# A change to a kernel

A Trainium2 kernel in raw Bass. Each change is traced through the code before it is run; then its result is given, and at the end why.

## The inputs

From the reference program:

~~~python
D_MODEL = 1024
BATCH = 1
SEQ = 512
DEPTH = 2
GRID_W = 64
CTX_LEN = 256
N_MIXERS = 2
N_A_LAYERS = (DEPTH + N_MIXERS - 1) // N_MIXERS
N_B_LAYERS = DEPTH // N_MIXERS
D_RNN = D_MODEL
CONV_W = 4
LRU_BLOCKS = 8
LRU_BLOCK = D_RNN // LRU_BLOCKS
LRU_C = 8.0
MLA_HEADS = 16
QK_NOPE = 64
QK_ROPE = 32
QK_DIM = QK_NOPE + QK_ROPE
V_DIM = 64
Q_LORA = 384
KV_LORA = 256
ROPE_FREQS = QK_ROPE // 4
ROPE_BASE = 10000.0
Q_BLOCK = 128
ATTN_SCALE = QK_DIM ** -0.5
N_EXPERTS = 16
D_EXPERT = 1024
CAPACITY_FACTOR = 2
EPS = 1e-6
kernel_name = "hybrid_rglru_mla_ecmoe_dit"
_drawn_inputs = setup_inputs
def setup_inputs(seed: int = 0) -> dict:
    key = jax.random.key(seed)
    ks = jax.random.split(key, 32)
    f32 = jnp.float32
    nrm = lambda k, shape, s: jax.random.normal(k, shape, f32) * s
    a0 = jax.random.uniform(ks[12], (N_A_LAYERS, 2, D_RNN), f32, 0.9, 0.999)
    return {
        "x": nrm(ks[0], (BATCH, SEQ, D_MODEL), 1.0),
        "c": nrm(ks[1], (BATCH, D_MODEL), 1.0),
        "ctx": nrm(ks[2], (BATCH, CTX_LEN, D_MODEL), 1.0),
        "c_ctx": nrm(ks[3], (D_MODEL,), 1.0),
        "ada_w": nrm(ks[4], (DEPTH, D_MODEL, 6 * D_MODEL), 0.5 * D_MODEL ** -0.5),
        "ada_b": nrm(ks[5], (DEPTH, 6 * D_MODEL), 0.01),
        "norm_mix": 1.0 + nrm(ks[6], (DEPTH, D_MODEL), 0.01),
        "norm_ffn": 1.0 + nrm(ks[7], (DEPTH, D_MODEL), 0.01),
        "norm_final": 1.0 + nrm(ks[8], (D_MODEL,), 0.01),
        "lru_w_in": nrm(ks[9], (N_A_LAYERS, D_MODEL, 2 * D_RNN), D_MODEL ** -0.5),
        "lru_conv_w": nrm(ks[10], (N_A_LAYERS, CONV_W, D_RNN), CONV_W ** -0.5),
        "lru_conv_b": nrm(ks[11], (N_A_LAYERS, D_RNN), 0.01),
        "lru_gate_w": nrm(ks[13], (N_A_LAYERS, 2, 2, LRU_BLOCKS, LRU_BLOCK, LRU_BLOCK), LRU_BLOCK ** -0.5),
        "lru_gate_b": nrm(ks[14], (N_A_LAYERS, 2, 2, D_RNN), 0.01),
        "lru_lambda": jnp.log(a0) - jnp.log1p(-a0),
        "lru_w_out": nrm(ks[15], (N_A_LAYERS, D_RNN, D_MODEL), D_RNN ** -0.5),
        "mla_w_in": nrm(ks[16], (N_B_LAYERS, D_MODEL, Q_LORA + KV_LORA + QK_ROPE), D_MODEL ** -0.5),
        "mla_q_norm": 1.0 + nrm(ks[17], (N_B_LAYERS, Q_LORA), 0.01),
        "mla_kv_norm": 1.0 + nrm(ks[18], (N_B_LAYERS, KV_LORA), 0.01),
        "mla_w_uq": nrm(ks[19], (N_B_LAYERS, Q_LORA, MLA_HEADS * QK_DIM), Q_LORA ** -0.5),
        "mla_w_ukv": nrm(ks[20], (N_B_LAYERS, KV_LORA, MLA_HEADS * (QK_NOPE + V_DIM)), KV_LORA ** -0.5),
        "mla_w_o": nrm(ks[21], (N_B_LAYERS, MLA_HEADS * V_DIM, D_MODEL), (MLA_HEADS * V_DIM) ** -0.5),
        "moe_router": nrm(ks[22], (DEPTH, D_MODEL, N_EXPERTS), D_MODEL ** -0.5),
        "moe_w_up": nrm(ks[23], (DEPTH, N_EXPERTS, D_MODEL, 2 * D_EXPERT), D_MODEL ** -0.5),
        "moe_w_down": nrm(ks[24], (DEPTH, N_EXPERTS, D_EXPERT, D_MODEL), D_EXPERT ** -0.5),
    }
def setup_inputs(seed=0):
    import zlib
    import numpy as np
    out = dict(_drawn_inputs(seed))
    spreads = {}
    factors = {'ctx': 2.748,
     'ada_b': 3.467,
     'norm_mix': 8.0,
     'norm_ffn': 8.0,
     'norm_final': 36.629,
     'lru_conv_b': 5.348,
     'lru_gate_b': 8.0,
     'mla_q_norm': 22.359,
     'mla_kv_norm': 24.216}
    for name, (base, spread) in spreads.items():
        noise = np.random.default_rng([zlib.crc32(name.encode()), seed]).standard_normal(out[name].shape)
        drawn = base * np.exp(spread * noise) if base else spread * noise
        out[name] = __import__('jax').numpy.asarray(drawn.astype(out[name].dtype))
    for name, factor in factors.items():
        out[name] = (out[name] * factor).astype(out[name].dtype)
    return out
~~~

## The kernel

This version passes the check below. Parts that the changes do not touch are left out, as marked.

~~~python
from contextlib import ExitStack
import numpy as np
import concourse.bass as bass
from concourse import mybir
ALU = mybir.AluOpType
ACT = mybir.ActivationFunctionType
F32 = mybir.dt.float32
F32R = mybir.dt.float32r
U32 = mybir.dt.uint32
AX_X = mybir.AxisListType.X
P = 128
RING = 8
BANK = 512
# ... lines 14 to 17 left out
class Chain:
    def __init__(self, eng, sem):
        self.eng, self.sem, self.n = eng, sem, 0
    def step(self, ins):
        self.n = self.n + 1
        ins.then_inc(self.sem, 1)
        self.eng.wait_ge(self.sem, self.n)
def build(nc, x, c, ctx, c_ctx, ada_w, ada_b, norm_mix, norm_ffn, norm_final, lru_w_in, lru_conv_w, lru_conv_b,
          lru_gate_w, lru_gate_b, lru_lambda, lru_w_out, mla_w_in, mla_q_norm, mla_kv_norm, mla_w_uq, mla_w_ukv,
          mla_w_o, moe_router, moe_w_up, moe_w_down, rope, out):
    TL, D = x.shape[1], x.shape[2]
    TC = ctx.shape[1]
    T = TL + TC
    KD = D // P
    TLT, TT = TL // P, T // P
    L, E = moe_router.shape[0], moe_router.shape[2]
    F = moe_w_down.shape[2]
    CAPL, CAPC = 2 * TL // E, 2 * TC // E
    CAP = [CAPL + CAPC, CAPL]
    FFT = [TT, TLT]
    QL, KVL = mla_q_norm.shape[1], mla_kv_norm.shape[1]
    ROPE = mla_w_in.shape[2] - QL - KVL
    H = 16
    NOPE = mla_w_uq.shape[2] // H - ROPE
    QK = NOPE + ROPE
    VD = mla_w_ukv.shape[2] // H - NOPE
    HG = 4
    NG = H // HG
    LAG = 3
    KQ, KKV = QL // P, KVL // P
# ... lines 48 to 57 left out
    NCH = 21
    EARLY = (14, 15, 16, 17, 18, 19, 20)
    chunks, slot_loads, slot_turns = [], [0] * NCH, [0] * NCH
    place = {}
    def chunk(name, slot):
        place[name] = (slot, slot_loads[slot] + 1, slot_turns[slot] + 1)
# ... lines 64 to 102 left out
        if name is not None and name not in place:
# ... lines 104 to 152 left out
    with ExitStack() as es:
        def sb(name, shape, dt=F32, st=es):
            return st.enter_context(nc.sbuf_tensor("sb_" + name, shape, dt))
        def sem(name):
            return es.enter_context(nc.semaphore(name))
        wide = es.enter_context(nc.psum_tensor("wide", [P, 4, BANK], F32))
        duo = es.enter_context(nc.psum_tensor("duo", [P, 2, BANK], F32))
# ... lines 160 to 200 left out
        st, (areaH, areaL, areaY, units, gmix, _) = phase(
            ("areaH", [P, 8, T], F32), ("areaL", [P, 8, T], F32), ("areaY", [P, 8, T], F32), ("units", [P, 13, T], F32),
            ("gmix", [P, 2, D], F32), ("keepw", [P, 2, D], F32))
        st.close()
        st, (hT_hi, hT_lo, _, _, w_hi0, w_lo0) = phase(
            ("hT_hi", [P, KD, T], F32R), ("hT_lo", [P, KD, T], F32R), ("keepY", [P, 8, T], F32), ("keepu", [P, 13, T], F32),
            ("w_hi0", [P, 2, KD, P], F32R), ("w_lo0", [P, 2, KD, P], F32R))
        st.close()
        st, (_, _, wo_a, Y_lo, _, wo_b, _, _, wo_c) = phase(
            ("out_x", [P, TT, D], F32), ("out_hT", [P, KD, 3 * P], F32), ("wo_a", [P, 3, D], F32R), ("Y_lo", [P, 8, T], F32R),
            ("out_xn", [P, TT, D], F32), ("wo_b", [P, 3, D], F32R), ("out_gap", [P, T], F32), ("out_gmix", [P, 2, D], F32),
            ("wo_c", [P, 2, D], F32R))
        st.close()
        st, (_, OT_hi, _, wo1_a, _, OT_lo, _, wo1_b) = phase(
            ("keep_x", [P, TLT, D], F32), ("OT_hi", [P, 2, KD, P], F32R), ("keep_gmix1", [P, D], F32), ("wo1_a", [P, 3, D], F32R),
            ("keep_rope", [P, P + 4 * TLT * FQ + 8 * HG * FQ], F32), ("OT_lo", [P, KD, TL], F32R), ("keep_xn3", [P, TLT - 1, D], F32),
            ("wo1_b", [P, 1, D], F32R))
# ... lines 218 to 220 left out
        st, (_, ckv_lo, cq_lo_b) = phase(("keep_xl", [P, TLT, D], F32), ("ckv_lo", [P, TT, KKV, P], F32R), ("cq_lo_b", [P, 4, P], F32R))
# ... lines 222 to 224 left out
        cqT, ckvT, _, ropes, rtmp = [sb(n, s, d, mla_keep) for n, s, d in (
# ... lines 226 to 233 left out
        sub, (OT, q_hi, q_lo, k_hi, k_lo, V, qtok, prob, PT, asum, uq_hi, kv_hi, cq_lo_a) = phase(
            ("OT", [P, KD, TL], F32), ("q_hi", [P, HG, TL], F32R), ("q_lo", [P, HG, TL], F32R),
            ("k_hi", [P, HG, T], F32R), ("k_lo", [P, HG, T], F32R),
            ("V", [P, TT, HG, VD], F32), ("qtok", [P, 2, HG, P], F32),
            ("prob", [P, LAG, T], F32), ("PT", [P, 2, 2, TT, P], F32), ("asum", [P, 3, 8], F32),
            ("uq_hi", [P, KQ, HG * QK], F32R), ("kv_hi", [P, KKV, 2, HG, VD], F32R), ("cq_lo_a", [P, 8, P], F32R))
        sub.close()
        sub, (_, xn3, hT3) = phase(("OTkeep", [P, KD, TL], F32), ("xn3", [P, TLT, D], F32), ("hT3", [P, KD, 3 * P], F32))
# ... lines 242 to 251 left out
        st, (_, gffn1) = phase(("keep_ring_x", [P, 9728 + (NCH - RING) * 2048], F32), ("gffn1", [P, D], F32))
        st.close()
        st, (_, ye1, ye_hi, pick, place_of, xg1, xT1, hid1) = phase(
            ("keep_x1", [P, TLT, D], F32), ("ye1", [P, D], F32), ("ye_hi", [P, D], F32R), ("pick", [P, TL], F32R),
            ("place_of", [P, TL], F32), ("xg1", [P, D], F32), ("xT1", [P, KD, P], F32), ("hid1", [P, BANK], F32))
        st.close()
        st, (_, nf) = phase(("keep_xg1", [P, 7 * D], F32), ("nf", [P, D], F32))
        st.close()
        st, (_, ye_lo) = phase(("keep_x1l", [P, TLT, D], F32), ("ye_lo", [P, D], F32R))
# ... lines 261 to 266 left out
        used = [sem(f"used{s}") for s in range(NCH)]
        s_const, s_parA, s_parB, s_router = [sem(n) for n in ("s_const", "s_parA", "s_parB", "s_router")]
# ... lines 269 to 275 left out
        s_hhi, s_hlo, s_whi, s_wlo = [sem(n) for n in ("s_hhi", "s_hlo", "s_whi", "s_wlo")]
# ... lines 277 to 301 left out
        s_mz, s_mzs, s_cqn, s_cqtr, s_cqT, s_qhi, s_khi = [sem(n) for n in (
            "s_mz", "s_mzs", "s_cqn", "s_cqtr", "s_cqT", "s_qhi", "s_khi")]
        s_q, s_qtok, s_qtr, s_qT, s_kv, s_krt, s_krl, s_kT = [sem(n) for n in (
            "s_q", "s_qtok", "s_qtr", "s_qT", "s_kv", "s_krt", "s_krl", "s_kT")]
        s_S, s_max, s_exp, s_pn, s_ptr, s_PTd, s_PTa, s_av, s_OT, s_rs = [sem(n) for n in (
            "s_S", "s_max", "s_exp", "s_pn", "s_ptr", "s_PTd", "s_PTa", "s_av", "s_OT", "s_rs")]
        s_krr, s_vp, s_V = sem("s_krr"), sem("s_vp"), sem("s_V")
        s_fin, s_out = sem("s_fin"), sem("s_out")
        s_dve, s_act = sem("s_dve"), sem("s_act")
        s_dloop = sem("s_dloop")
# ... lines 312 to 338 left out
        def out_w(lay, k):
            name = ("w_o" if lay else "lru_out", k // 2)
            half = slice((k % 2) * D, (k % 2 + 1) * D)
# ... lines 342 to 353 left out
        def key_job(j):
            part, pair = divmod(j, 2)
# ... lines 356 to 359 left out
        GW0, GW = 4 * KD, KQ + KKV
# ... lines 361 to 368 left out
        def turn_angles(eng, dst, src, n, t, done=None):
            x1 = src.rearrange("p n (a h f) -> p n a h f", a=2, h=2)[:, :, :, 0, :]
            x2 = src.rearrange("p n (a h f) -> p n a h f", a=2, h=2)[:, :, :, 1, :]
            o1 = dst.rearrange("p n (a h f) -> p n a h f", a=2, h=2)[:, :, :, 0, :]
            o2 = dst.rearrange("p n (a h f) -> p n a h f", a=2, h=2)[:, :, :, 1, :]
            cos, sin = [ropes[:, t, i, :].rearrange("p (a f) -> p a f", a=2).unsqueeze(1).to_broadcast([P, n, 2, FQ]) for i in range(2)]
            tmp = [rtmp[:, j, 0:n * 2 * FQ].rearrange("p (n a f) -> p n a f", n=n, a=2) for j in range(4)]
            for j, (a_, b_) in enumerate(((x1, cos), (x2, sin), (x1, sin), (x2, cos))):
                ins = eng.tensor_tensor(tmp[j], a_, b_, ALU.mult)
                if done:
                    ins.then_inc(done, 1)
            return ins, [(o1, tmp[0], tmp[1], ALU.subtract), (o2, tmp[2], tmp[3], ALU.add)]
        def mla_lhs(t):
            tile = slice(t * P, (t + 1) * P)
            return hT2[:, :, tile], hT2_hi[:, t, :].rearrange("p (k n) -> p k n", k=KD), hT2_lo[:, :, tile]
        MLA_W0, MLA_L0 = 3 * KD, KD + TT
        def cq_lo(k, t):
            at = t * KQ + k
            return cq_lo_a[:, at, :] if at < 8 else cq_lo_b[:, at - 8, :]
        def uq_w(g, k):
            slot, cols_ = place["uq", k][0], slice(g * HG * QK, (g + 1) * HG * QK)
            return ring[:, slot, cols_], uq_hi[:, k, :], ring_r[:, slot, cols_]
        def kv_w(g, k, part):
            cols_ = slice(g * BANK, (g + 1) * BANK)
            slot = place["ukv", k][0]
            at = slice(NOPE * part, NOPE * part + NOPE)
            w = ring[:, slot, cols_].rearrange("p (h n) -> p h n", h=HG)[:, :, at]
            if part == 1:
                return w, kv_hi[:, k, 1, :, :], ring_r[:, slot, cols_].rearrange("p (h n) -> p h n", h=HG)[:, :, at]
            return w, kv_hi[:, k, 0, :, :], (k_wlo0, k_wlo1)[k][:].rearrange("p (h n) -> p h n", h=HG)
        def mod_bank(i):
            return duo[:, 1, :] if i <= 3 else wide[:, 1, :] if i == 4 else wide[:, 3, :]
        def in_banks(p):
# ... lines 402 to 407 stand in the diff
            return turned[:, 0, :], turned[:, 1, :], duo[:, 0, :]
        def unit(u):
            (pair, t), hh = divmod(u // 2, TLT), u % 2
            return 2 * pair + hh, t, pair, hh
        def in_weights(p):
            return ring_at(in_name(p)).rearrange("p (k n) -> p k n", k=KD)[:, :, (blocks[p][1] % 2) * P:(blocks[p][1] % 2 + 1) * P]
        def seg(a, i):
            return a[:, 0:TL] if i == 0 else a[:, TL:T]
        block = es.enter_context(nc.Block())
        @block.sync
        def _(sp):
# ... lines 419 to 427 left out
            def load(name, slot, before):
                if before >= 1:
                    sp.wait_ge(used[slot], before)
# ... lines 431 to 505 left out
        def _(pe):
            mm = nc.tensor.matmul
# ... lines 508 to 518 left out
            def ada_chunk(i, k, *owed):
# ... lines 520 to 529 left out
                ins.then_inc(used[place[("ada", i, k)][0]], 1)
# ... lines 531 to 550 left out
            pe.wait_ge(s_parB, 96)
# ... lines 552 to 571 left out
            def first_blocks(last):
                done = [last]
                for k in range(KD):
                    pe.wait_ge(s_hlo, k + 1)
                    for p in range(2):
                        if k == 0:
                            pe.wait_ge(s_wlo, p + 1)
# ... lines 579 to 581 left out
            def in_project(p, *done):
# ... lines 583 to 588 left out
                pe.wait_ge(s_wlo, p + 1)
# ... lines 590 to 592 left out
            def gates(n, d):
# ... lines 594 to 607 left out
                mm(i_lat, w[:, KD + n, :], seg(xc, 0), start=True, stop=True).then_inc(s_gmm, 1)
# ... lines 609 to 627 left out
            def out_project(lay, s, names):
                n_t = FFT[lay]
                pe.wait_ge(s_router, 16 * L)
                def first_two():
# ... lines 632 to 644 left out
                    for t in range(2):
                        for k in range(KD):
                            if t == 0:
                                pe.wait_ge(s_wlo, W0[lay] + k + 1)
# ... lines 649 to 652 left out
                def product(t, k0, k1):
# ... lines 654 to 658 left out
                    for k in range(k0, k1):
                        _, w_hi, w_lo = out_w(lay, k)
# ... lines 661 to 664 left out
                        if t == n_t - 1 and k % 2 and k < KD - 1:
                            ins.then_inc(used[place[names[k // 2]][0]], 1)
# ... lines 667 to 678 left out
                def turn_logits(t):
# ... lines 680 to 682 left out
                    turn(duo[:, 1, 0:P], logit_parts[:]).then_inc(s_logt, 1)
# ... lines 684 to 690 left out
                else:
                    pe.wait_ge(s_OT, 2 * NG + 2)
# ... lines 693 to 748 left out
            def experts(lay):
# ... lines 750 to 760 left out
                def add_rows(p, t, halves=(0, 1)):
                    if t == 0 and halves[0] == 0:
                        pe.wait_ge(s_ylo, p + 1)
                    for n in halves:
# ... lines 765 to 767 left out
                        half = slice(n * BANK, (n + 1) * BANK)
                        mm(wide[:, 2 + n, :], pick[:, t * P:(t + 1) * P], ye_hi[:, half], start=True, stop=False)
                        mm(wide[:, 2 + n, :], pick[:, t * P:(t + 1) * P], ye_lo[:, half], start=False, stop=True).then_inc(s_acc, 1)
                def up(e, first):
# ... lines 772 to 775 left out
                    for group in range(0, KD, KD):
                        for k in range(group, group + KD):
# ... lines 778 to 784 left out
                            if lay == 1:
                                ins.then_inc(used[place["up", lay, e, k][0]], 1)
# ... lines 787 to 789 left out
                        if lay == 0:
                            for k in range(group, group + KD):
# ... lines 792 to 795 left out
                                ins.then_inc(used[place["up", lay, e, k][0]], 1)
# ... lines 797 to 815 left out
                def down(e):
# ... lines 817 to 822 left out
                    for h in range(2):
                        for c in (2 * h, 2 * h + 1):
# ... lines 825 to 830 left out
                            if lay == 1:
                                ins.then_inc(used[place["down", lay, e, c][0]], 1)
                                if e >= 2 and e % 2 == 0 and e < E - 2:
                                    add_rows(e // 2 - 1, c)
                    if lay == 0:
                        for c in range(4):
# ... lines 837 to 842 left out
                            ins.then_inc(used[place["down", lay, e, c][0]], 1)
# ... lines 844 to 862 left out
                if lay == 1:
                    add_last_rows()
            pe.wait_ge(s_sig, 2 * KD)
            idle_products(duo[:, 0, :], 20)
            out_project(0, 1, [("lru_out", j) for j in range(4)])
            turn_choice(0)
            experts(0)
            for k in range(KD):
# ... lines 871 to 876 stand in the diff
            idle_products(duo[:, 0, :], 7)
            for step in range(TT + 1):
                if step < TT:
                    t = step
                    if t >= 2:
                        pe.wait_ge(s_cqn, t - 1)
                    else:
                        pe.wait_ge(s_ye[0], E + 1)
# ... lines 885 to 888 left out
                    for k in range(KD):
                        if t == 0:
                            pe.wait_ge(s_wlo, MLA_W0 + k + 1)
                        _, w_hi, w_lo = mla_w(k)
                        for i, (lhs, w) in enumerate(((lhs_hi, w_hi), (lhs_lo, w_hi), (lhs_hi, w_lo))):
                            edge = dict(start=k == 0 and i == 0, stop=k == KD - 1 and i == 2)
                            if t < TLT:
                                mm(wide[:, b, 0:QL], lhs[:, k, :], w[:, 0:QL], **edge)
                            ins = mm(wide[:, b + 1, 0:MZ - QL], lhs[:, k, :], w[:, QL:MZ], **edge)
                        if t == TT - 1 and k in (2, 5):
                            ins.then_inc(used[place[("mla_in", k // 3)][0]], 1)
# ... lines 900 to 902 left out
                if step >= 1:
                    t = step - 1
                    pe.wait_ge(s_cqn, t + 1)
                    if step == TT - 2:
                        idle_products(wide[:, 2, :], 10)
                    if t >= 1:
                        pe.wait_ge(s_cqT, t)
                    for k in range(KQ if t < TLT else 0):
                        turn(duo[:, 0, k * P:(k + 1) * P], cqn[:, t % 2, k * P:(k + 1) * P])
                    for k in range(KKV):
                        ins = turn(duo[:, 1, k * P:(k + 1) * P], cqn[:, t % 2, QL + k * P:QL + (k + 1) * P])
# ... lines 914 to 923 stand in the diff
                    pe.wait_ge(*((s_kT, g * 4 + (j + 1)) if j else (s_OT, g * 2 + 2)))
                    if j == 0:
                        pe.wait_ge(s_wlo, GW0 + GW * (g + 1))
                    pair, cols_, n = key_job(j)
                    out = duo[:, 1, 0:n]
                    for k in range(KKV):
                        w_hi = kv_hi[:, k, 0, 2 * pair:2 * pair + 2, :].rearrange("p h n -> p (h n)")
                        w_lo = (k_wlo0, k_wlo1)[k][:, 2 * pair * NOPE:(2 * pair + 2) * NOPE]
                        c_hi, c_lo = ckvT[:, k, cols_], ckv_lo[:, cols_.start // P:cols_.stop // P, k, :]
                        ins = mm(out, w_hi, c_hi, start=k == 0, stop=False)
                        if g == NG - 1 and j == TLT - 2 and k == 0:
                            ins.then_inc(used[place["uq", KQ - 1][0]], 1)
                        mm(out, w_lo, c_hi, start=False, stop=False)
                        ins = mm(out.rearrange("p (t n) -> p t n", n=P), w_hi, c_lo, start=False, stop=k == KKV - 1)
                    ins.then_inc(s_kv, 1)
                def v_project(t):
                    if t == 3:
                        pe.wait_ge(s_kT, g * 4 + 5)
                    if t >= 4:
                        pe.wait_ge(s_V, g * 6 + (t - 1))
                    out = v_bank(t).rearrange("p (h n) -> p h n", h=HG)
                    for k in range(KKV):
                        _, w_hi, w_lo = kv_w(g, k, 1)
                        c_hi, c_lo = ckvT[:, k, t * P:(t + 1) * P], ckv_lo[:, t, k, :]
                        for i, (c, w) in enumerate(((c_hi, w_hi), (c_lo, w_hi), (c_hi, w_lo))):
                            ins = mm(out, c, w, start=k == 0 and i == 0, stop=k == KKV - 1 and i == 2)
# ... lines 950 to 971 stand in the diff
                    if t >= 2:
                        pe.wait_ge(s_qT, g * 4 + t)
# ... lines 974 to 984 stand in the diff
                    turn_queries(t)
                v_project(1)
                k_project(TLT - 1)
                pe.wait_ge(s_krl, 3)
                def scores(u):
                    h, t, _, _ = unit(u)
                    if h == 0:
                        pe.wait_ge(s_qT, g * 4 + (t + 2))
                    if u == 0:
                        pe.wait_ge(s_kT, g * 4 + 4)
                    if u == 1:
                        pe.wait_ge(s_V, g * 6 + 2)
                    if u == 2 * TLT:
                        pe.wait_ge(s_krl, 4)
                    pe.wait_ge(s_exp, g * 16 + (u + 1))
                    b = 2 * (u % 2)
                    for n, (q, k_) in enumerate(((q_hi, k_hi), (q_hi, k_lo), (q_lo, k_hi))):
                        q, edge = q[:, h, t * P:(t + 1) * P], dict(start=n == 0, stop=n == 2)
                        ins = mm(wide[:, b, :], q, k_[:, h, 0:TL], **edge)
                        if g == NG - 1 and u == TT - 2 and n == 0:
                            ins.then_inc(used[place["ukv", KKV - 1][0]], 1)
                        ins = mm(wide[:, b + 1, 0:TC], q, k_[:, h, TL:T], **edge)
                    ins.then_inc(s_S, 1)
                def turn_probs(u):
                    pe.wait_ge(s_pn, g * 16 + (u + 1))
                    pe.wait_ge(s_PTa, g * 16 + (u + 1))
# ... lines 1011 to 1013 left out
                    pe.wait_ge(s_PTd, g * 16 + (u + 1))
# ... lines 1015 to 1017 left out
                def values(w):
                    pe.wait_ge(s_PTa, g * 16 + (2 * w + 3))
                    pe.wait_ge(s_PTd, g * 16 + (2 * w + 3))
                    if w == 0:
                        pe.wait_ge(s_V, g * 6 + 6)
                    _, t, pair, _ = unit(2 * w)
# ... lines 1024 to 1047 left out
        def _(act):
# ... lines 1049 to 1073 left out
            def plain(t):
                act.wait_ge(s_xtr, 2 * t + 1)
                fn(areaL[:, 0:4, t * P:(t + 1) * P], turned[:, 0, :].rearrange("p (k n) -> p k n", k=4), ACT.Copy).then_inc(s_hTa, 1)
# ... lines 1077 to 1081 left out
            def in_hi(p):
# ... lines 1083 to 1086 left out
                fn(w_hi0[:, p % 2], in_weights(p), ACT.Copy).then_inc(s_whi, 1)
# ... lines 1088 to 1153 left out
            def out_weights_hi(lay, *ks):
                for k in ks:
# ... lines 1156 to 1158 left out
                    if lay and 3 <= k < 7:
                        j = (k - 3) // 2
                        act.wait_ge(used[WO_SLOTS[j]], place["uq", 1 + j][2])
                    fn(hi, w, ACT.Copy).then_inc(s_whi, 1)
            def out_lhs_hi(lay, t):
# ... lines 1164 to 1166 left out
                fn(hi, x_, ACT.Copy).then_inc(s_hhi, 1)
# ... lines 1168 to 1170 left out
            def norm_and_logits(lay):
# ... lines 1172 to 1179 left out
                for t in range(2):
                    x_, hi, _ = out_lhs(lay, t)
                    fn(hi[:, EARLY_K[lay]:KD, :], x_[:, EARLY_K[lay]:KD, :], ACT.Copy).then_inc(s_hhi, 1)
                out_weights_hi(lay, *range(early_w, KD))
                def logits_out(t):
# ... lines 1185 to 1187 left out
                    fn(logit_parts[:], duo[:, 0, 0:P], ACT.Copy).then_inc(s_logc, 1)
# ... lines 1189 to 1219 left out
            def experts(lay):
                M = CAP[lay]
                done = lay * E
                def silu(e):
                    slot, _, n = place["up", lay, e, KD - 1]
                    act.wait_ge(used[slot], n)
# ... lines 1226 to 1229 left out
                def hidden(e):
# ... lines 1231 to 1234 left out
                    fn(hidnT[lay][:], banks[:, 0, :].rearrange("p (k m) -> p k m", k=4), ACT.Copy).then_inc(s_hidT, 1)
                def output_rows(e):
                    slot, _, n = place["down", lay, e, 3]
                    act.wait_ge(used[slot], n)
# ... lines 1239 to 1246 left out
                    fn(yd[CAPL:M, :], both[3 * CAPC:4 * CAPC, :], ACT.Copy).then_inc(s_yhi, 1)
                def rows_hi(p):
                    act.wait_ge(s_ye[1], 4 * p + 4)
                    fn(ye_hi[:], ye1[:], ACT.Copy).then_inc(s_yhi, 1)
# ... lines 1251 to 1273 left out
            for k in range(KD):
# ... lines 1275 to 1277 left out
                fn(hi, w, ACT.Copy).then_inc(s_whi, 1)
            def mla_rows(t):
# ... lines 1280 to 1283 left out
                fn(hi, h, ACT.Copy).then_inc(s_hhi, 1)
            def query_weights_hi(g, k):
# ... lines 1286 to 1288 left out
                else:
                    act.wait_ge(s_q, g * 4)
                w, hi, _ = uq_w(g, k)
                fn(hi, w, ACT.Copy).then_inc(s_whi, 1)
# ... lines 1293 to 1302 left out
            def latent_hi(t):
# ... lines 1304 to 1307 left out
                for k in range(KKV):
                    ins = fn(ckvT[:, k, tile], duo[:, 1, k * P:(k + 1) * P], ACT.Identity, scale=pB[:, B_KVN + k:B_KVN + k + 1])
# ... lines 1310 to 1314 left out
            for t in range(TT):
# ... lines 1316 to 1324 left out
                fn(mx[:, 3, t:t + 1], mx[:, 1, t:t + 1], ACT.Sqrt, bias=eps[:, 0:1], scale=1.0 / KVL).then_inc(s_mzs, 1)
                if t + 3 < TT:
                    squares(2, t + 3)
                if t + 2 < TT:
                    mla_rows(t + 2)
                if t >= 1:
                    latent_hi(t - 1)
                if 1 <= t <= KQ:
                    query_weights_hi(0, t - 1)
                if t == KQ + 1:
# ... lines 1335 to 1352 stand in the diff
                    fn(q_hi[:, :, t * P:(t + 1) * P], turned[:, t % 2, :].rearrange("p (h n) -> p h n", h=HG),
                       ACT.Copy, scale=SCALE).then_inc(s_qhi, 1)
                    if t + 1 < TLT:
                        query_front(g, t + 1)
                    pair, cols_, n = key_job(t)
                    act.wait_ge(s_kv, g * 4 + (t + 1))
# ... lines 1359 to 1364 stand in the diff
                        rows_ = slice(NOPE, P) if h == 0 else slice(0, NOPE)
                        ins = fn(k_lo[rows_, 2 + h, :], k_lo[rows_, h, :].bitcast(F32), ACT.Copy)
                    ins.then_inc(s_krl, 1)
                for u in range(HG * TLT + LAG):
                    if u >= LAG:
                        w, hh = divmod(u - LAG, 2)
                        act.wait_ge(s_ptr, g * 32 + (2 * (u - LAG) + 1))
                        if hh == 0 and w >= 2:
                            act.wait_ge(s_av, g * 8 + (w - 1))
                        fn(PT[:, w % 2, hh, 0:4, :], turned[:, 0, :].rearrange("p (k n) -> p k n", k=4),
                           ACT.Copy).then_inc(s_PTa, 1)
                    if u < HG * TLT:
# ... lines 1377 to 1380 left out
                        fn(prob[:, u % LAG, :], wide[:, b:b + 2, :].rearrange("p a n -> p (a n)")[:, 0:T], ACT.Exp,
                           bias=asum[:, 0, u % 4:u % 4 + 1], accum_out=asum[:, 1, u % 4:u % 4 + 1]).then_inc(s_exp, 1)
                    if g < NG - 1 and 5 <= u < 5 + KQ:
                        query_weights_hi(g + 1, u - 5)
                    if g < NG - 1 and 5 + KQ <= u < 5 + KQ + KKV:
                        key_value_weights_hi(g + 1, u - 5 - KQ)
                if g < NG - 1:
# ... lines 1388 to 1406 left out
        def _(dve):
# ... lines 1408 to 1410 left out
            def mark(s_, n):
                v.memset(marks[:, marked[0]:marked[0] + 1], 1.0).then_inc(s_, n)
                marked[0] += 1
# ... lines 1414 to 1425 left out
            def ada_read(i):
                name = ("ada", i, KD - 1)
                dve.wait_ge(used[place[name][0]], place[name][2])
# ... lines 1429 to 1469 left out
            e_, s_, s2, acc = lam[:, 1, :], lam[:, 5, :], lam[:, 6, :], lam[:, 7, :]
# ... lines 1471 to 1483 left out
            def in_lo(p):
                dve.wait_ge(s_whi, p + 1)
                v.tensor_tensor(w_lo0[:, p % 2], in_weights(p), w_hi0[:, p % 2].bitcast(F32), ALU.subtract).then_inc(s_wlo, 1)
# ... lines 1487 to 1551 left out
            def out_weights_lo(lay, *ks):
                for k in ks:
                    w, hi, lo = out_w(lay, k)
                    dve.wait_ge(s_whi, W0[lay] + k + 1)
                    v.tensor_tensor(lo, w, hi.bitcast(F32), ALU.subtract).then_inc(s_wlo, 1)
# ... lines 1557 to 1578 left out
            def added(i, t, n, bank):
                half = slice(n * BANK, (n + 1) * BANK)
                dve.wait_ge(s_acc, i + 1)
                v.tensor_tensor(x_b[:, t, half], x_b[:, t, half], wide[:, bank, :], ALU.add).then_inc(s_added, 1)
# ... lines 1583 to 1655 left out
            def experts(lay):
# ... lines 1657 to 1680 left out
                def output_rows(e):
# ... lines 1682 to 1684 left out
                    dve.wait_ge(used[slot], n)
                    if lay == 1:
                        own = slice(e % 2 * CAPL, (e % 2 + 1) * CAPL)
                        for n in (1, 0):
                            src, half = slice(n * CAPL, (n + 1) * CAPL), slice(n * BANK, (n + 1) * BANK)
# ... lines 1690 to 1802 left out
            for k in range(KD):
                w, hi, lo = mla_w(k)
                dve.wait_ge(s_whi, MLA_W0 + k + 1)
                v.tensor_tensor(lo, w, hi.bitcast(F32), ALU.subtract).then_inc(s_wlo, 1)
# ... lines 1807 to 1811 left out
            def query_weights_lo(g, k):
                dve.wait_ge(s_whi, GW0 + GW * g + k + 1)
                w, hi, lo = uq_w(g, k)
                v.tensor_tensor(lo, w, hi.bitcast(F32), ALU.subtract).then_inc(s_wlo, 1)
            def key_value_weights_lo(g, k):
                dve.wait_ge(s_whi, GW0 + GW * g + KQ + k + 1)
                for part in range(2):
                    w, hi, lo = kv_w(g, k, part)
                    ins = v.tensor_tensor(lo, w, hi.bitcast(F32), ALU.subtract)
                ins.then_inc(s_wlo, 1)
            for t in range(3):
# ... lines 1823 to 1828 stand in the diff
                    b = 2 * (t % 2)
                    dve.wait_ge(s_mzs, t + 1)
                    if t:
                        dve.wait_ge(s_cqn, t)
                    if t < TLT:
                        v.reciprocal(lam[:, 4, t:t + 1], mx[:, 2, t:t + 1])
                    chain.step(v.reciprocal(lam[:, 5, t:t + 1], mx[:, 3, t:t + 1]))
                    if t < TLT:
                        v.tensor_scalar(cqn[:, t % 2, 0:QL], wide[:, b, 0:QL], lam[:, 4, t:t + 1], None, ALU.mult)
                    v.tensor_scalar(cqn[:, t % 2, QL:QL + KVL], wide[:, b + 1, 0:KVL], lam[:, 5, t:t + 1], None, ALU.mult)
                    kr = wide[:, b + 1, KVL:KVL + ROPE]
                    if t < TLT:
                        if t >= 2:
                            dve.wait_ge(s_krr, 7 * (t - 1) + 1)
                        v.tensor_copy(kraw[:, t % 2, :], kr).then_inc(s_cqn, 1)
                    else:
                        if t == TLT:
                            dve.wait_ge(s_krr, 1)
                        v.tensor_copy(krope[:, t, :].rearrange("p (a n) -> p a n", a=2)[:, :, 0:ROPE],
                                      kr.unsqueeze(1).to_broadcast([P, 2, ROPE])).then_inc(s_cqn, 1)
# ... lines 1849 to 1852 left out
                if step >= 1:
                    t = step - 1
                    dve.wait_ge(s_qhi, t + 1)
                    tile = slice(t * P, (t + 1) * P)
                    for k in range(KQ if t < TLT else 0):
                        v.scalar_tensor_tensor(cq_lo(k, t), duo[:, 0, k * P:(k + 1) * P], pB[:, B_QN + k:B_QN + k + 1],
                                               cqT[:, k, tile].bitcast(F32), ALU.mult, ALU.subtract)
                    for k in range(KKV):
                        ins = v.scalar_tensor_tensor(ckv_lo[:, t, k, :], duo[:, 1, k * P:(k + 1) * P], pB[:, B_KVN + k:B_KVN + k + 1],
                                                     ckvT[:, k, tile].bitcast(F32), ALU.mult, ALU.subtract)
# ... lines 1863 to 1893 stand in the diff
                def k_rest(j):
                    pair, cols_, n = key_job(j)
                    for h in range(2):
                        rows_ = slice(h * NOPE, (h + 1) * NOPE)
                        dve.wait_ge(s_khi, g * 8 + (2 * j + h + 1))
                        ins = v.tensor_tensor(k_lo[rows_, 2 * pair + h, cols_], duo[rows_, 1, 0:n],
                                              k_hi[rows_, 2 * pair + h, cols_].bitcast(F32), ALU.subtract)
                    ins.then_inc(s_kT, 1)
                def q_rest(t):
                    cols_ = slice(t * P, (t + 1) * P)
                    dve.wait_ge(s_qhi, TT + g * 4 + (t + 1))
                    v.scalar_tensor_tensor(q_lo[:, :, cols_], turned[:, t % 2, :].rearrange("p (h n) -> p h n", h=HG), SCALE,
                                           q_hi[:, :, cols_].bitcast(F32), ALU.mult, ALU.subtract).then_inc(s_qT, 1)
                def turned_rest(h):
                    rows_ = slice(NOPE, P) if h == 0 else slice(0, NOPE)
# ... lines 1909 to 1922 stand in the diff
                k_rest(TLT - 1)
                U = HG * TLT
                def pair_out(pair):
                    dve.wait_ge(s_av, g * 8 + (4 * pair + 4))
                    v.tensor_copy(OT[:, g * 2 + pair:g * 2 + pair + 1, :], duo[:, pair:pair + 1, :]).then_inc(s_OT, 1)
                for u in range(U + LAG):
                    if 1 <= u <= U:
                        dve.wait_ge(s_exp, g * 16 + (u + 2))
                        c_ = (u - 1) % 4
                        v.reciprocal(asum[:, 2, c_:c_ + 1], asum[:, 1, c_:c_ + 1]).then_inc(s_rs, 1)
                    if u < U:
                        b = 2 * (u % 2)
                        dve.wait_ge(s_S, g * 16 + (u + 1))
                        v.tensor_reduce(asum[:, 0, u % 4:u % 4 + 1], wide[:, b:b + 2, :].rearrange("p a n -> p (a n)")[:, 0:T],
# ... lines 1937 to 1939 left out
                    if u >= LAG:
# ... lines 1941 to 1944 left out
                        v.tensor_copy(PT[:, w % 2, hh, 4:TT, :],
                                      turned[:, 1, 0:2 * P].rearrange("p (k n) -> p k n", k=2)).then_inc(s_PTd, 1)
# ... lines 1947 to 1976 left out
        def _(pool):
# ... lines 1978 to 2007 left out
            ):
                pool.dma_start(dst, src).then_inc(s_parB, 16)
# ... lines 2010 to 2022 left out
            for v_ in range(2):
                pool.dma_start(gmix[:, v_, :], mods[0, v_:v_ + 1, 2 * D:3 * D].to_broadcast([P, D])).then_inc(s_bcast[0], 16)
# ... lines 2025 to 2039 left out
            def experts(lay):
# ... lines 2041 to 2043 left out
                def gains():
                    for v_, lo, hi in ((0, 0, CAPL), (1, CAPL, M)):
                        pool.dma_start(gffn[lo:hi, :], mods[0, v_:v_ + 1, 5 * D:6 * D].to_broadcast([hi - lo, D])).then_inc(s_scat, 16)
                if lay == 1:
                    pool.dma_start(gffn1[:], mods[1, 0:1, 5 * D:6 * D].to_broadcast([P, D])).then_inc(s_bcast[0], 16)
# ... lines 2049 to 2051 left out
                if lay == 1:
# ... lines 2053 to 2058 left out
                    pool.dma_start(nf[:], norm_final.rearrange("(a d) -> a d", a=1).to_broadcast([P, D])).then_inc(s_bcast[1], 16)
# ... lines 2060 to 2081 left out
            pool.dma_start(gmix1[:], mods[1, 0:1, 2 * D:3 * D].to_broadcast([P, D])).then_inc(s_bcast[1], 16)
            pool.dma_start(ropes[:], rope.rearrange("(t p) i f -> p t i f", p=P)).then_inc(s_parB, 16)
            g_.memset(krope[:], 0.0).then_inc(s_krr, 1)
            pool.wait_ge(s_parB, 112)
            for t in range(TLT):
                pool.wait_ge(s_cqn, t + 1)
                if t >= 1:
                    pool.wait_ge(s_krr, 7 * t + 1)
                _, rest = turn_angles(g_, krope[:, t:t + 1, 0:ROPE], kraw[:, t % 2:t % 2 + 1, :], 1, t, s_krr)
                pool.wait_ge(s_krr, 7 * t + 5)
                for o, a_, b_, op in rest:
                    g_.tensor_tensor(o, a_, b_, op).then_inc(s_krr, 1)
                pool.wait_ge(s_krr, 7 * t + 7)
                g_.tensor_copy(krope[:, t, NOPE:NOPE + ROPE], krope[:, t, 0:ROPE]).then_inc(s_krr, 1)
# ... lines 2096 to 2125 left out
~~~

## The check

Each version is built for the chip and then run in the instruction-level simulator with its race detector on. The run must end, and the outputs must be finite and agree with the reference within bounds. A version can fail by a data race, a semaphore race, a deadlock, NaN or inf, wrong values, a read of memory that it has not written, or a refusal by the build. The simulator fills memory that was never written with NaN and refuses most reads of bytes that still belong to an earlier tile.

## Change 1, to the kernel above

~~~diff
--- before.py
+++ after.py
@@ -402,6 +402,8 @@
             if p == 2 * KD - 1:
                 return turned[:, 0, :], turned[:, 1, 0:TC]
             return wide[:, 2 * (p % 2), :], wide[:, 2 * (p % 2) + 1, 0:TC]
+        def q_bank(g, t):
+            return (wide[:, 2, :] if g == 0 and t == 0 else duo[:, 0, :])[:, 0:HG * QK]
         def gate_banks(u):
             if u == 2 * KD - 1:
                 return wide[:, 2, :], wide[:, 3, :], wide[:, 0, :]
@@ -871,6 +873,25 @@
                 ada_chunk(5, k)
             turn_mods(5)
             idle_products(duo[:, 0, :], 48)
+            def q_project(g, t, ks=range(KQ)):
+                if ks[0] == 0:
+                    if g == 0 and t < 2:
+                        pe.wait_ge(s_wlo, GW0 + KQ)
+                    else:
+                        pe.wait_ge(*((s_qtok, g * 4 + (t + 2)) if t else (s_OT, g * 2 + 1)))
+                        if t:
+                            pe.wait_ge(s_mzs, TT + g * 4 + t)
+                        else:
+                            pe.wait_ge(s_wlo, GW0 + GW * g + KQ)
+                for k in ks:
+                    _, w_hi, w_lo = uq_w(g, k)
+                    c_hi, c_lo = cqT[:, k, t * P:(t + 1) * P], cq_lo(k, t)
+                    for i, (c, w) in enumerate(((c_hi, w_hi), (c_lo, w_hi), (c_hi, w_lo))):
+                        ins = mm(q_bank(g, t), c, w, start=k == 0 and i == 0, stop=k == KQ - 1 and i == 2)
+                    if g == NG - 1 and t == TLT - 1 and k < KQ - 1:
+                        ins.then_inc(used[place["uq", k][0]], 1)
+                if ks[-1] == KQ - 1:
+                    ins.then_inc(s_q, 1)
             turn_tile(2, 0)
             idle_products(duo[:, 0, :], 5)
             turn_tile(2, 1)
@@ -914,10 +935,13 @@
                         if step == TT and k == 0:
                             ins.then_inc(used[place[("mla_in", 2)][0]], 1)
                     ins.then_inc(s_cqtr, 1)
+                    if step == TT - 1:
+                        q_project(0, 0)
             pe.wait_ge(s_krr, 7 * TLT + 1)
             for t in range(TT):
                 ins = turn(wide[:, t // 4, t % 4 * P:(t % 4 + 1) * P], krope[:, t, :])
             ins.then_inc(s_krt, 1)
+            q_project(0, 1)
             pe.wait_ge(s_cqT, TT)
             for g in range(NG):
                 def k_project(j):
@@ -950,22 +974,6 @@
                         if g == NG - 1 and t == TT - 1 and k < KKV - 1:
                             ins.then_inc(used[place["ukv", k][0]], 1)
                     ins.then_inc(s_vp, 1)
-                def q_project(g, t, ks=range(KQ)):
-                    if ks[0] == 0:
-                        pe.wait_ge(*((s_qtok, g * 4 + (t + 2)) if t else (s_OT, g * 2 + 1)))
-                        if t:
-                            pe.wait_ge(s_mzs, TT + g * 4 + t)
-                        else:
-                            pe.wait_ge(s_wlo, GW0 + GW * g + KQ)
-                    for k in ks:
-                        _, w_hi, w_lo = uq_w(g, k)
-                        c_hi, c_lo = cqT[:, k, t * P:(t + 1) * P], cq_lo(k, t)
-                        for i, (c, w) in enumerate(((c_hi, w_hi), (c_lo, w_hi), (c_hi, w_lo))):
-                            ins = mm(duo[:, 0, 0:HG * QK], c, w, start=k == 0 and i == 0, stop=k == KQ - 1 and i == 2)
-                        if g == NG - 1 and t == TLT - 1 and k < KQ - 1:
-                            ins.then_inc(used[place["uq", k][0]], 1)
-                    if ks[-1] == KQ - 1:
-                        ins.then_inc(s_q, 1)
                 def turn_queries(t):
                     pe.wait_ge(s_qtok, g * 4 + (t + 3))
                     pe.wait_ge(s_mzs, TT + g * 4 + (t + 1))
@@ -974,11 +982,10 @@
                     for h in range(HG):
                         ins = turn(turned[:, t % 2, h * P:(h + 1) * P], qtok[:, t % 2, h, :])
                     ins.then_inc(s_qtr, 1)
-                if g == 0:
-                    q_project(0, 0)
                 turn_queries(0)
                 for t in range(1, TLT):
-                    q_project(g, t)
+                    if g or t > 1:
+                        q_project(g, t)
                     k_project(t - 1)
                     if t == TLT - 1:
                         v_project(0)
@@ -1335,18 +1342,18 @@
                     for k in range(KKV):
                         key_value_weights_hi(0, k)
             latent_hi(TT - 1)
-            act.wait_ge(s_krt, 1)
-            rope_rows = wide[:, 0:2, :].rearrange("p a n -> p (a n)")[:, 0:T]
-            for h in range(2):
+            def rope_keys(h):
+                act.wait_ge(s_krt, 1)
+                rope_rows = wide[:, 0:2, :].rearrange("p a n -> p (a n)")[:, 0:T]
                 rows_ = slice(NOPE, P) if h == 0 else slice(0, NOPE)
-                ins = fn(k_hi[rows_, h:HG:2, :], rope_rows[rows_].unsqueeze(1).to_broadcast([NOPE, 2, T]), ACT.Copy)
-            ins.then_inc(s_krl, 1)
+                return fn(k_hi[rows_, h:HG:2, :], rope_rows[rows_].unsqueeze(1).to_broadcast([NOPE, 2, T]), ACT.Copy)
             def query_front(g, t):
                 act.wait_ge(s_dloop, g * 4 + (t + 1))
-                q4 = duo[:, 0, 0:HG * QK].rearrange("p (h n) -> p h n", h=HG)
+                q4 = q_bank(g, t).rearrange("p (h n) -> p h n", h=HG)
                 q_tok = qtok[:, t % 2, :, :].rearrange("p h n -> p (h n)").rearrange("p (a b n) -> p a b n", a=2, b=4)
                 fn(q_tok[:, :, 0:4:3, :], q4[:, :, 0:NOPE].rearrange("p (a b) n -> p a b n", a=2), ACT.Copy).then_inc(s_mzs, 1)
             query_front(0, 0)
+            rope_keys(0)
             for g in range(NG):
                 for t in range(TLT):
                     act.wait_ge(s_qtr, g * 4 + (t + 1))
@@ -1359,6 +1366,8 @@
                     for h in range(2):
                         rows_ = slice(h * NOPE, (h + 1) * NOPE)
                         fn(k_hi[rows_, 2 * pair + h, cols_], duo[rows_, 1, 0:n], ACT.Copy).then_inc(s_khi, 1)
+                    if g == 0 and t == 0:
+                        rope_keys(1).then_inc(s_krl, 1)
                 if g == 0:
                     act.wait_ge(s_krl, 3)
                     for h in range(2):
@@ -1823,6 +1832,22 @@
                 normed_tile(2, t)
                 if t >= 1:
                     mla_rows(t - 1)
+            loop_chain = Chain(dve, s_dloop)
+            def q_tile(g, t):
+                dve.wait_ge(s_q, g * 4 + (t + 1))
+                dve.wait_ge(s_qtok, g * 4 + (t + 2))
+                if t >= 2:
+                    dve.wait_ge(s_qtr, g * 4 + (t - 1))
+                q4 = q_bank(g, t).rearrange("p (h n) -> p h n", h=HG)
+                q_tok = qtok[:, t % 2, :, :].rearrange("p h n -> p (h n)").rearrange("p (a b n) -> p a b n", a=2, b=4)
+                ins, rest = turn_angles(v, q4[:, :, NOPE:QK], q4[:, :, NOPE:QK], HG, t)
+                loop_chain.step(ins)
+                for o, (_, a_, b_, op) in enumerate(rest):
+                    for pair in range(2):
+                        heads = slice(2 * pair, 2 * pair + 2)
+                        half = q_tok[:, pair, 1:3, 0:ROPE].rearrange("p b (a h f) -> p b a h f", a=2, h=2)[:, :, :, o, :]
+                        ins = v.tensor_tensor(half, a_[:, heads], b_[:, heads], op)
+                ins.then_inc(s_qtok, 1)
             for step in range(TT + 1):
                 if step < TT:
                     t = step
@@ -1863,31 +1888,18 @@
                     ins.then_inc(s_cqT, 1)
                 if 2 <= step < 2 + KQ:
                     query_weights_lo(0, step - 2)
-                if step == 2 + KQ:
+                if step == TT - 1:
+                    dve.wait_ge(s_parB, 112)
+                    v.memset(qtok[:].rearrange("p a h n -> p (a h n)").rearrange("p (a b n) -> p a b n", a=4, b=4)[:, :, 1:3, ROPE:NOPE], 0.0)
+                    mark(s_qtok, 2)
+                    q_tile(0, 0)
+                if step == TT:
                     for k in range(KKV):
                         key_value_weights_lo(0, k)
             dve.wait_ge(s_cqT, TT)
-            dve.wait_ge(s_parB, 112)
-            v.memset(qtok[:].rearrange("p a h n -> p (a h n)").rearrange("p (a b n) -> p a b n", a=4, b=4)[:, :, 1:3, ROPE:NOPE], 0.0)
-            for s_, n in ((s_qtok, 2), (s_qT, 1), (s_kT, 1), (s_exp, 2), (s_PTa, 1), (s_PTd, 1), (s_OT, 2)):
+            for s_, n in ((s_qT, 1), (s_kT, 1), (s_exp, 2), (s_PTa, 1), (s_PTd, 1), (s_OT, 2)):
                 mark(s_, n)
-            loop_chain = Chain(dve, s_dloop)
             for g in range(NG):
-                def q_tile(g, t):
-                    dve.wait_ge(s_q, g * 4 + (t + 1))
-                    dve.wait_ge(s_qtok, g * 4 + (t + 2))
-                    if t >= 2:
-                        dve.wait_ge(s_qtr, g * 4 + (t - 1))
-                    q4 = duo[:, 0, 0:HG * QK].rearrange("p (h n) -> p h n", h=HG)
-                    q_tok = qtok[:, t % 2, :, :].rearrange("p h n -> p (h n)").rearrange("p (a b n) -> p a b n", a=2, b=4)
-                    ins, rest = turn_angles(v, q4[:, :, NOPE:QK], q4[:, :, NOPE:QK], HG, t)
-                    loop_chain.step(ins)
-                    for o, (_, a_, b_, op) in enumerate(rest):
-                        for pair in range(2):
-                            heads = slice(2 * pair, 2 * pair + 2)
-                            half = q_tok[:, pair, 1:3, 0:ROPE].rearrange("p b (a h f) -> p b a h f", a=2, h=2)[:, :, :, o, :]
-                            ins = v.tensor_tensor(half, a_[:, heads], b_[:, heads], op)
-                    ins.then_inc(s_qtok, 1)
                 def v_tile(t):
                     dve.wait_ge(s_vp, g * 6 + (t + 1))
                     v.tensor_copy(V[:, t, :, :], v_bank(t).rearrange("p (h n) -> p h n", h=HG)).then_inc(s_V, 1)
@@ -1909,14 +1921,12 @@
                     dve.wait_ge(s_krl, h + 1)
                     v.tensor_tensor(k_lo[rows_, h, :], wide[rows_, 0:2, :].rearrange("p a n -> p (a n)")[:, 0:T],
                                     k_hi[rows_, h, :].bitcast(F32), ALU.subtract).then_inc(s_krl, 1)
-                if g == 0:
-                    q_tile(0, 0)
                 for t in range(1, TLT):
                     q_tile(g, t)
                     q_rest(t - 1)
                     k_rest(t - 1)
-                    if g == 0 and t < 3:
-                        turned_rest(t - 1)
+                    if g == 0 and t >= 2:
+                        turned_rest(t - 2)
                 v_tile(0)
                 v_tile(1)
                 q_rest(TLT - 1)
~~~

### Trace

1. Hunks in order.
 - `q_bank` is new: group 0 tile 0 goes to `wide[:, 2, 0:384]`, every other tile to `duo[:, 0, 0:384]`.
 - `q_project` moves above the latent loop on PE. For g=0 and t<2 it waits only on `s_wlo >= GW0 + KQ`.
 - PE calls `q_project(0, 0)` at the end of step TT-1=5, and `q_project(0, 1)` after the key turns (`s_krt`).
 - The old definition, the `g == 0` call and the group 0 t=1 call are removed from the group loop.
 - ACT: the rope-key copies become `rope_keys(h)`. h=0 runs after `query_front(0, 0)`; h=1 runs after key job 0 and increments `s_krl`.
 - DVE: `loop_chain` and `q_tile` move up. At step 5 DVE waits on `s_parB`, does the `qtok` memset and `mark(s_qtok, 2)`, and runs `q_tile(0, 0)`. `key_value_weights_lo(0, k)` moves from step 5 to step 6. `turned_rest` moves one trip later.
 - Sizes: TLT=4, TT=6, KQ=3, KKV=2, HG=4, FQ=8, QK=96.

2. Does PE's early `q_project(0, 0)` have its operands? It reads `cqT[:, k, 0:128]` and `cq_lo(k, 0)`. PE in step 5 has t=4 and ran `pe.wait_ge(s_cqT, t)`, so `s_cqT >= 4`. DVE increments that once per step after `dve.wait_ge(s_qhi, t + 1)`, so tiles 0 to 3 are complete, the ACT-written high parts included. Weights: `query_weights_lo(0, 0..2)` runs at DVE steps 2, 3, 4, lifting `s_wlo` from 4*KD=32 to 35, which is GW0+KQ. The waits cover both operands.

3. Is bank wide 2 free at that point? The latent products use `b = 2*(t%2)`. t=3 is the last to write columns 0:QL into wide 2; t=5 writes only `wide[:, 3]`, because of `if t < TLT`. DVE reads wide 2 for t=3 before `s_cqn` reaches 4, having waited on ACT's `s_mzs`. PE has passed `s_cqn >= 5`. The idle products at step 4 are on PE itself. Bank 3 is a different bank, so DVE's t=5 read there does not collide.

4. Is bank duo 0 free for `q_project(0, 1)`? The last latent turn into duo 0 is t=3 at step 4, and its readers are finished at `s_cqT >= 4`, as in step 2. Tile 0 now lies in wide 2, so DVE and ACT may still be reading that without touching duo 0. The missing `s_qtok` and `s_mzs` waits for t=1 therefore cost nothing in duo 0. Tile 2 waits on `s_qtok >= 4` and `s_mzs >= TT + 2`, which cover tile 1's readers.

5. Can the new order deadlock? DVE step 5 waits on `s_q >= 1`, which PE posts at the end of its step 5. PE's step 5 needs `s_cqn >= 5` and `s_cqT >= 4`, both from DVE step 4 or earlier. PE step 6 needs `s_cqn >= 6` and `s_cqT >= 5`, both incremented by DVE before it enters `q_tile(0, 0)`. No cycle is visible.
 `key_value_weights_lo` at step 6 still precedes the group loop, where PE waits on `GW0 + GW`. ACT's `query_front(0, 0)` needs `s_dloop >= 1`, from that DVE tile.

6. Rope keys: `rope_keys(0)` carries no increment, but the ScalarE queue is strict FIFO and the later `rope_keys(1)` carries it; the Trainium skill's PSUM page states FIFO for that queue. `s_krl` becomes 1 after key job 0. `turned_rest(0)` at t=2 waits for 1 and makes 2, `turned_rest(1)` at t=3 waits for 2 and makes 3. ACT then waits for 3, and PE waits for 3 before scores overwrite wide 0. Job 0 needs `s_kv >= 1`, whose PE inputs do not depend on `s_krl`. This chain closes.

7. Constants for DVE's early tile: `ropes` comes by DMA on `s_parB`; `dve.wait_ge(s_parB, 112)` moved along with the memset. `q_tile(0, 0)` waits on `s_qtok >= 2`, supplied by `mark(s_qtok, 2)` just before. `qtok` shares space through the phases; what it lies over is in lines left out.

8. Scratch for DVE's early tile: `turn_angles` uses `tmp = [rtmp[:, j, 0:n * 2 * FQ] ... for j in range(4)]`, whichever engine is passed. DVE passes n=HG=4, so it writes columns 0:64 of each of four rows. Pool calls `turn_angles(g_, krope[:, t:t + 1, 0:ROPE], ..., 1, t, s_krr)` and writes columns 0:16 of the same four rows. The bytes overlap.
 Did something order them before? Yes. `q_project(0, 0)` stood inside the group loop, behind `pe.wait_ge(s_krr, 7 * TLT + 1)`, that is 29, after Pool's last use. DVE's first tile waited on `s_q >= 1` and inherited that.

9. Is there a substitute in the new order? `q_project(0, 0)` is issued before PE's `s_krr` wait, so `s_q >= 1` no longer implies 29. DVE's own waits: at t=2 `s_krr >= 8`, at t=3 `s_krr >= 15`, and at t=4 `dve.wait_ge(s_krr, 1)`. At t=5 none. The strongest, 15, proves that Pool's t=0 and t=1 are finished.
 Pool t=2 takes `s_krr` from 15 to 22 and t=3 from 22 to 29. Each does four mults into `rtmp`, then a subtract and an add that read it. Pool t=3 starts on `s_cqn >= 4`, posted by DVE step 3, and no wait by DVE, PE or ACT before step 5's tile asks for its end.

10. Could an indirect wait carry it? PE reaches `q_project(0, 0)` through `s_cqn`, `s_cqT` and `s_wlo`, all fed by DVE and ACT. `s_mzs` and `s_qhi` come from ACT on PSUM contents. `s_parB >= 112` is a DMA issued before Pool's loop. No printed line of another engine reads Pool's rotated `krope` until PE's later turn. Lines 1849 to 1852 and 885 to 888 are left out; no printed line there supplies an `s_krr` wait.
 Pool in turn never waits on DVE's `s_dloop` or `s_qtok`. So Pool's t=2 and t=3 accesses of `rtmp[:, 0:4, 0:16]` and DVE's writes are unordered both ways. The Trainium skill's overview says engines run in parallel unless a semaphore is put between them.

11. Weighing: PSUM banks, operand arrival, counts and progress close. The shared `rtmp` scratch does not: hoisting `q_tile(0, 0)` ahead of the `s_krr >= 29` wait leaves Pool's last two key rotations and DVE's first query rotation free to overlap in the same bytes. Wrong values might follow from a clobbered product, but the race detector would meet the unordered pair first. The forecast is a data race on `rtmp` between Pool and DVE.

Verdict before the run: it fails with a data race (chance of passing: 6 in 100).

### Result

The version failed with a data race.

~~~text
RaceCondition: Single-core race (core 0)
WRITE(sb_rtmp) without proper synchronization with prior op READ(sb_rtmp) which is Pool instruction #122, but this WRITE is only synchronized with Pool instructions through #110.
Prior Instruction I-13546 :  PL TensorTensor wait:S[s_krr]>=26 out=[dt.float32@sb_krope_set+384:[[768, 128], [16, 2], [1, 8]]] in=[dt.float32@sb_rtmp_set:[[256, 128], [1, 16]], dt.float32@sb_rtmp_set+64:[[256, 128], [1, 16]]] op=AluOpType.subtract  update:S[s_krr]++1
Current Instruction I-11964 : DVE TensorTensor wait:S[s_qtok]>=2 out=[dt.float32@sb_rtmp_set:[[256, 128], [1, 64]]] in=[dt.float32@wide_set+1088:[[2048, 128], [96, 4], [16, 2], [1, 8]], dt.float32@sb_ropes_set:[[128, 128], [0, 4], [1, 16]]] op=AluOpType.mult 
~~~

## Trying a fix

Step 9 found it. The message's DVE write of `sb_rtmp` is `q_tile(0, 0)`'s first mult; Pool #122, gated by `s_krr >= 26` (7*3+5), is tile 3's subtract. The repair needs DVE to wait for `s_krr >= 29` before that tile, leaving PE's early projection alone.

~~~diff
--- before.py
+++ after.py
@@ -1893,4 +1893,5 @@
                     v.memset(qtok[:].rearrange("p a h n -> p (a h n)").rearrange("p (a b n) -> p a b n", a=4, b=4)[:, :, 1:3, ROPE:NOPE], 0.0)
                     mark(s_qtok, 2)
+                    dve.wait_ge(s_krr, 7 * TLT + 1)
                     q_tile(0, 0)
                 if step == TT:
~~~

The count 1 + 4*7 = 29 covers every Pool read and write of `rtmp`. Pool tile 3 needs only `s_cqn >= 4`, posted at DVE step 3, so the wait adds no cycle in the printed lines. The remaining risk is a second fault hidden behind this one: the earlier `qtok` memset over space placed in left-out lines, or the moved rope-key copies. The printed waits seem to close both, so passing is likely. Chance of passing: 85 in 100.

The patched version passed the check.

The pass confirms that the added wait removes the reported race and that the simulated run then ends without a deadlock; the patched version was not run on a chip. The patch cures the fault. "Pool tile 3 needs only `s_cqn >= 4`" leaves out its own `s_krr` waits (22, 26, 28) and the earlier `s_parB` wait; DVE feeds none of these. Pool's last `rtmp` reader posts 28, so 28 would do. DVE's tile loses its overlap with Pool's last rotations.

## Why change 1 failed

The rule is in the Trainium skill's overview: engines run in parallel and only semaphores order them. Before the change, PE's wait for 29 stood ahead of `q_project(0, 0)`, so that product's `s_q` increment also told DVE that Pool had finished with the scratch. A chip could mix the two engines' products in `krope` or the queries; this was not run.

The trace in hindsight. Steps 8 to 10 decided it, and they hold: the shared `rtmp` rows, the lost 29, and DVE's remaining 15. Two points rested on left-out lines: what `qtok` lies over (step 7), and whether an unseen line supplied an `s_krr` wait (step 10). The message settles the second: no unseen line supplied a sufficient one. The pass of the patched version bears out, in the simulator, the closings of steps 2 to 6 on bank reuse, progress and the `s_krl` chain, and shows no conflict from the earlier `qtok` memset.

To carry over. When work is hoisted above a semaphore wait on one engine, list what other engines inherited from that wait through the hoisted instruction's own increment, including shared scratch such as `rtmp` that a helper takes for whichever engine calls it.
